# A change to a kernel

A Trainium2 kernel in Tile for eight cores. Each change is traced through the code before it is run; then its result is given, and at the end why.

## The inputs

From the reference program:

~~~python
D_MODEL = 1024
BATCH = 1
SEQ = 1024
DEPTH = 1
GRID_W = 64
CTX_LEN = 256
RET_HEADS = 4
RET_DV = D_MODEL // (2 * RET_HEADS)
RET_DK = RET_DV // 2
HG_HEADS = 4
HG_DV = D_MODEL // (2 * HG_HEADS)
HG_DK = HG_DV
RET_QK_W = RET_HEADS * RET_DK
RET_V_W = RET_HEADS * RET_DV
HG_K_W = HG_HEADS * HG_DK
HG_V_W = HG_HEADS * HG_DV
PROJ_WIDTHS = (RET_QK_W, RET_QK_W, RET_V_W, RET_V_W, HG_K_W, HG_K_W, HG_K_W, HG_V_W, HG_V_W)
PROJ_W = sum(PROJ_WIDTHS)
CHUNK = 64
ROPE_BASE = 10000.0
EPS = 1e-6
N_EXPERTS = 32
TOP_K = 4
D_FF = D_MODEL
SWIGLU_LIMIT = 7.0
SWIGLU_ALPHA = 1.702
MOE_BLOCK = 128
kernel_name = "hybrid_retention_hgrn2_moe_dit"
_drawn_inputs = setup_float32
def setup_float32(seed: int = 0) -> dict:
    key = jax.random.key(0)
    ks = jax.random.split(key, 20)
    f32 = jnp.float32
    sd = D_MODEL ** -0.5
    nrm = lambda k, s: jax.random.normal(k, s, f32)
    return {
        "x": nrm(ks[0], (BATCH, SEQ, D_MODEL)),
        "c": nrm(ks[1], (BATCH, D_MODEL)),
        "ctx": nrm(ks[2], (BATCH, CTX_LEN, D_MODEL)),
        "c_ctx": nrm(ks[3], (D_MODEL,)),
        "w_ada": nrm(ks[4], (DEPTH, D_MODEL, 6 * D_MODEL)) * sd,
        "b_ada": nrm(ks[5], (DEPTH, 6 * D_MODEL)) * 0.02,
        "norm_mix_w": 1.0 + 0.02 * nrm(ks[6], (DEPTH, D_MODEL)),
        "norm_ffn_w": 1.0 + 0.02 * nrm(ks[7], (DEPTH, D_MODEL)),
        "w_in": nrm(ks[8], (DEPTH, D_MODEL, PROJ_W)) * sd,
        "w_out": nrm(ks[9], (DEPTH, D_MODEL, D_MODEL)) * sd,
        "hg_lb": nrm(ks[10], (DEPTH + 1, 2, HG_K_W)) * 0.5,
        "hg_norm_w": 1.0 + 0.02 * nrm(ks[11], (DEPTH, HG_DV)),
        "router_w": nrm(ks[12], (DEPTH, D_MODEL, N_EXPERTS)) * sd,
        "router_b": nrm(ks[13], (DEPTH, N_EXPERTS)) * 0.01,
        "w1": nrm(ks[14], (DEPTH, N_EXPERTS, D_MODEL, 2 * D_FF)) * sd,
        "b1": nrm(ks[15], (DEPTH, N_EXPERTS, 2 * D_FF)) * 0.02,
        "w2": nrm(ks[16], (DEPTH, N_EXPERTS, D_FF, D_MODEL)) * (D_FF ** -0.5),
        "b2": nrm(ks[17], (DEPTH, N_EXPERTS, D_MODEL)) * 0.02,
        "norm_final_w": 1.0 + 0.02 * nrm(ks[18], (D_MODEL,)),
    }
def setup_float32(seed=0):
    import zlib
    import numpy as np
    out = dict(_drawn_inputs(seed))
    spreads = {}
    factors = {'hg_lb': 2.714,
     'hg_norm_w': 2.982,
     'router_b': 2.855,
     'b1': 6.587,
     'b2': 8.0,
     'norm_final_w': 2.874}
    for name, (base, spread) in spreads.items():
        noise = np.random.default_rng([zlib.crc32(name.encode()), seed]).standard_normal(out[name].shape)
        drawn = base * np.exp(spread * noise) if base else spread * noise
        out[name] = jnp.asarray(drawn.astype(out[name].dtype))
    for name, factor in factors.items():
        out[name] = (out[name] * factor).astype(out[name].dtype)
    return out
def setup_inputs():
    return {k: jnp.asarray(v).astype(jnp.bfloat16) for k, v in setup_float32(0).items()}
~~~

## The kernel

This version passes the check below. Parts that the changes do not touch are left out, as marked.

~~~python
import contextlib
import numpy as np
import ml_dtypes
import concourse.bass as bass
import concourse.tile as tile
from concourse import mybir
from concourse.kernels.custom_comms.mesh import (
    tile_mesh_allgather_device,
    tile_mesh_alltoall_device,
    tile_mesh_reducescatter_device,
)
BF = mybir.dt.bfloat16
F32 = mybir.dt.float32
I32 = mybir.dt.int32
U16 = mybir.dt.uint16
U32 = mybir.dt.uint32
ACT = mybir.ActivationFunctionType
OP = mybir.AluOpType
AX = mybir.AxisListType
GROUPS = [list(range(8))]
DEBUG = False
P = 128
D = 1024
CAP = 256
BIG = 8192.0
EPS = 1e-6
LB_FLOOR = 4.54e-5
def input_shard_spec():
    return {
        "w_ada": (None, None, ("core_a", "core_b", "hbm")),
        "b_ada": (None, ("core_a", "core_b", "hbm")),
        "w1": (None, None, None, None),
    }
def _tables():
    bf = ml_dtypes.bfloat16
    ident = np.eye(P, dtype=np.float32)
    anti = ident[::-1].copy()
    ia = np.stack([ident, anti]).astype(bf)
    n_freq = 16
    inv = 10000.0 ** (-np.arange(n_freq, dtype=np.float64) / n_freq)
    t = np.arange(1024)
    row, col = t // 64, t % 64
    ang = np.concatenate([row[:, None] * inv, col[:, None] * inv], axis=-1)
    cos, sin = np.cos(ang).T, np.sin(ang).T
    cosT = np.concatenate([cos, cos, cos, cos], 0)
    sinT = np.concatenate([-sin, sin, -sin, sin], 0)
    rope = np.zeros((2, P, 2, 1024), np.float32)
    for d in range(2):
        rope[d, :, 0] = cosT[:, ::-1] if d else cosT
        rope[d, :, 1] = sinT[:, ::-1] if d else sinT
    perm = np.zeros((P, P), np.float32)
    for m in range(P):
        perm[(m // 64) * 64 + (m % 64 + 32) % 64, m] = 1.0
    ksel = np.zeros((P, P), np.float32)
    for i in range(64):
        ksel[64 + i, i] = 1.0
    dec = np.zeros((8, P, 256), np.float32)
    cols = np.zeros((8, P, 8), np.float32)
    for pid in range(8):
        hd, dr = pid // 2, pid % 2
        lg = np.log1p(-(2.0 ** ((-6.0 if dr else -5.0) - 2.0 * hd)))
        s = np.arange(P)[:, None]
        tt = np.arange(P)[None, :]
        dec[pid, :, :P] = np.where(tt >= s, np.exp(lg * (tt - s)), 0.0) * 64 ** -0.5
        dec[pid, :, P:] = np.exp(lg * (np.arange(P) + 1))[None, :]
        cols[pid, :, 0] = np.exp(lg * (127 - np.arange(P))) * 64 ** -0.5
        cols[pid, :, 1] = np.exp(lg * (255 - np.arange(P))) * 64 ** -0.5
        cols[pid, :, 2] = np.exp(lg * 128)
        for j in range(4):
            cols[pid, :, 3 + j] = 4 * pid + j
        cols[pid, :, 7] = pid
    lt = np.triu(np.ones((P, P), np.float32), 1)
    consts = np.concatenate(
        [ident, anti, perm, ksel, lt, np.ones((P, P), np.float32),
         np.tile(np.arange(CAP, dtype=np.float32), (P, 1))], axis=1).astype(bf)
    causal = np.tile(np.triu(np.ones((P, P), np.uint16))[:, None, :], (1, 4, 1))
# ... lines 77 to 89 left out
def kernel(tc, ins, outs):
    nc = tc.nc
    pid = nc.partition_id()
    dr = pid % 2
    hd = pid // 2
    T = {k: nc.inline_tensor(v, name="tab_" + k) for k, v in _tables().items()}
    w1, w2 = ins["w1"], ins["w2"]
    part = nc.dram_tensor("moe_part", [1024 + P, D], BF)
    vall_d = nc.dram_tensor("v_all", [1024 + P, D], BF)
    ada_d = nc.dram_tensor("ada_all", [2, 8, 768], F32)
    ada_rows = ada_d[:, :, :].rearrange("w r f -> w (r f)")
    def dbg(name, ap, dt=F32):
        if DEBUG:
            shp = list(ap.shape)
            t = nc.dram_tensor("dbg_" + name, shp, dt)
            nc.sync.dma_start(out=t[tuple(slice(None) for _ in shp)], in_=ap)
    with (
        tc.sbuf_pool(name="keep", bufs=1) as keep,
        tc.sbuf_pool(name="wring", bufs=1) as wring,
        tc.psum_pool(name="psum", bufs=8) as psum,
        contextlib.ExitStack() as stack,
    ):
        def ps32(shape=None):
            return psum.tile([P, 512], F32, tag="ps", name="ps")
        def ps16():
            return psum.tile([P, 1024], BF, tag="ps", name="psb")
        cst = keep.tile([P, 6 * P + CAP], BF, name="cst")
        ident, anti, perm, ksel, ltri, ones = (cst[:, i * P:(i + 1) * P] for i in range(6))
        iota = cst[:, 6 * P:6 * P + CAP]
        cols = keep.tile([P, 8], F32, name="cols")
        meta = keep.tile([P, 64], F32, name="meta")
        trow = keep.tile([P, 8, 2], BF, name="trow")
        SYNC = mybir.DependencyInfo(mybir.DependencyClass.Sync, mybir.DependencyReason.DATA)
        pieces = []
        def w_dma(dst, src, after=None):
            r = nc.sync.dma_start(out=dst, in_=src)
            prev = after if after is not None else (pieces[-2] if len(pieces) > 1 else None)
            if prev is not None:
                tc.add_manual_dep(r.ins, prev.ins.name, SYNC, reason="paced weight stream")
            pieces.append(r)
        def load_w1(e, pool, after=None):
            a = pool.tile([P, 8, 2048], BF, tag="w1", name="w1t", bufs=2 if pool is wring else 1)
            src = w1[0, bass.ds(e, 1)].rearrange("o (k p) f -> p (o k) f", p=P)
            for q in range(4):
                w_dma(a[:, 2 * q:2 * q + 2], src[:, 2 * q:2 * q + 2], after if q == 0 else None)
            return a
        def load_w2(e, pool):
            b = pool.tile([P, 8, 1024], BF, tag="w2", name="w2t")
            src = w2[0, bass.ds(e, 1)].rearrange("o (k p) f -> p (o k) f", p=P)
            for q in range(2):
                w_dma(b[:, 4 * q:4 * q + 4], src[:, 4 * q:4 * q + 4])
            return b
        zero = keep.tile([P, 512], BF, name="zero")
        nc.scalar.preload_act_table_set("natural_log_exp_and_others")
        nc.gpsimd.memset(zero[:], 0.0)
        late_ctx = contextlib.ExitStack()
        stack.enter_context(late_ctx)
        with tc.sbuf_pool(name="mix", bufs=1) as mix, contextlib.ExitStack() as ctx:
            recv = mix.tile([P, 8, 384], BF, name="recv")
# ... lines 149 to 152 left out
            ct = pa.tile([P, 2, 8], BF, name="ct")
            nc.sync.dma_start(out=ct[:, 0, :], in_=ins["c"][0, :].rearrange("(p k) -> p k", p=P))
            nc.sync.dma_start(out=ct[:, 1, :], in_=ins["c_ctx"][:].rearrange("(p k) -> p k", p=P))
            wada = pa.tile([P, 8, 1280], BF, name="wada", tag="wu")[:, :, 0:768]
            wsrc = ins["w_ada"][0].rearrange("(p k) n -> p k n", p=P)
            for i in range(2):
                nc.sync.dma_start(out=wada[:, 4 * i:4 * i + 4], in_=wsrc[:, 4 * i:4 * i + 4])
            bada = pa.tile([2, 768], BF, name="bada")
            for i in range(2):
                nc.scalar.dma_start(out=bada[i:i + 1, :], in_=ins["b_ada"][:, :])
            ia = pa.tile([P, P], BF, name="ia")
            nc.scalar.dma_start(out=ia[:], in_=T["ia"][bass.ds(dr, 1)].rearrange("o p c -> (o p) c"))
            xs = []
            for i in range(10):
                xt = px.tile([P, D], BF, name=f"xt{i}")
                if i < 2:
                    src = ins["ctx"][0, bass.ds(i * P + dr * ((1 - 2 * i) * P), P), :]
                else:
                    j = i - 2
                    src = ins["x"][0, bass.ds(j * P + dr * ((7 - 2 * j) * P), P), :]
                nc.sync.dma_start(out=xt[:], in_=src)
                xs.append(xt)
            nc.gpsimd.dma_start(out=cst[:], in_=T["consts"][:, :])
            wt = pa.tile([P, 8, 768], BF, name="wt")
# ... lines 177 to 179 left out
            for o, n, off in wcols:
                nc.sync.dma_start(
                    out=wt[:, :, o:o + n],
                    in_=ins["w_in"][0, :, bass.ds(off, n)].rearrange("(k p) n -> p k n", p=P))
            nw = pa.tile([P, 8], BF, name="nw")
            hlb = pa.tile([P, 2], BF, name="hlb")
            hgn = mix.tile([P, 1], BF, name="hgn")
            with nc.allow_non_contiguous_dma(reason="column layout of a vector"):
                nc.gpsimd.dma_start(out=nw[:], in_=ins["norm_mix_w"][0, :].rearrange("(k p) -> p k", p=P))
                for i in range(2):
                    nc.gpsimd.dma_start(
                        out=hlb[:, i:i + 1],
                        in_=ins["hg_lb"][i, bass.ds(dr, 1), bass.ds(hd * 128, 128)].rearrange("o p -> p o"))
                nc.gpsimd.dma_start(out=hgn[:], in_=ins["hg_norm_w"][:, :].rearrange("o p -> p o"))
            nc.gpsimd.dma_start(out=cols[:], in_=T["cols"][bass.ds(pid, 1)].rearrange("o p c -> (o p) c"))
            rope = base.tile([P, 2, 1024], BF, name="rope")
            dec = base.tile([P, 256], BF, name="dec")
            causal = base.tile([P, 4, P], U16, name="causal")
            ce = pa.tile([P, 16], F32, name="ce")
# ... lines 199 to 202 left out
            cs = pa.tile([P, 2, 8], BF, name="cs")
            nc.vector.tensor_tensor(cs[:].rearrange("p a k -> p (a k)"), ce[:], ctf, OP.mult)
            mine = pa.tile([P, 768], F32, name="mine", tag="mine")[0:2, :]
# ... lines 206 to 210 left out
            for j in range(2):
                nc.vector.tensor_tensor(mine[:, j * 384:(j + 1) * 384], pts[j][:2, :384],
                                        bada[:, j * 384:(j + 1) * 384], OP.add)
            tile_mesh_allgather_device(tc, ada_d[:, :, :], mine, "R p f -> S p R f", replica_groups=GROUPS)
            a16 = pa.tile([16, 2, P], F32, name="a16")
            for w in range(2):
                nc.gpsimd.dma_start(out=a16[:, w, :], in_=ada_rows[w, 0:2 * D].rearrange("(a p) -> a p", p=P))
            idf = pa.tile([16, 16], F32, name="idf")
            nc.gpsimd.tensor_copy(idf[:], ident[:16, :16])
            pt = ps32()
            for w in range(2):
                nc.tensor.transpose(pt[:, w * 16:(w + 1) * 16], a16[:, w, :], idf[:])
            pv = pt[:, 0:32].rearrange("p (w a) -> p a w", w=2)
            sh1 = pa.tile([P, 8, 2], F32, name="sh1")
            a1 = pa.tile([P, 8, 2], F32, name="a1")
            got_ada = nc.vector.tensor_copy(sh1[:], pv[:, 0:8, :])
            nc.vector.tensor_scalar(a1[:], pv[:, 8:16, :], 1.0, None, OP.add)
            nc.vector.tensor_tensor(a1[:], a1[:], nw[:].unsqueeze(2).to_broadcast([P, 8, 2]), OP.mult)
            nc.sync.dma_start(out=rope[:], in_=T["rope"][bass.ds(dr, 1)].rearrange("o p a t -> (o p) a t"))
            nc.sync.dma_start(out=dec[:], in_=T["dec"][bass.ds(pid, 1)].rearrange("o p c -> (o p) c"))
            nc.sync.dma_start(out=causal[:], in_=T["causal"][:, :, :])
            nc.sync.dma_start(out=meta[:], in_=T["meta"][:, :])
            nc.sync.dma_start(out=trow[:], in_=T["trow"][:, :, :])
            wt1 = [load_w1(4 * pid, wring, after=got_ada)]
            wt2 = [load_w2(4 * pid, wring)]
            wt1.append(load_w1(4 * pid + 1, wring))
            for c in range(2):
                nc.sync.dma_start(out=part[:, c * 512:(c + 1) * 512].rearrange("(a p) f -> p a f", p=P),
                                  in_=zero[:].unsqueeze(1).to_broadcast([P, 9, 512]))
                nc.sync.dma_start(out=vall_d[1024:1024 + P, c * 512:(c + 1) * 512], in_=zero[:])
            lbc = base.tile([P, 4], F32, name="lbc")
            nc.vector.tensor_tensor(lbc[:, 0:1], hlb[:, 1:2], hlb[:, 0:1], OP.subtract)
# ... lines 243 to 248 left out
            ss = pa.tile([P, 10], F32, name="ss")
            rs = pa.tile([P, 10], F32, name="rs")
            epsc = keep.tile([P, 1], F32, name="epsc")
            nc.vector.memset(epsc[:], EPS)
            uT = pa.tile([P, 8, 1280], BF, name="uT", tag="wu")
# ... lines 254 to 256 left out
            for gi, (c0, nch) in enumerate(groups):
# ... lines 258 to 262 left out
                for c in range(c0, c0 + nch):
                    jr = px.tile([P, P], BF, name=f"jr{c}")
# ... lines 265 to 282 left out
            qk = base.tile([P, 1280], BF, name="qk")
            hq = base.tile([P, 1024], BF, name="hq")
            sig = base.tile([P, 1280], F32, name="sig")
            slot = [i + dr * (7 - 2 * i) for i in range(8)]
            def sigmoid(dst, src):
                nc.scalar.activation(out=dst, in_=src, func=ACT.Exp, scale=-1.0)
                nc.scalar.activation(out=dst, in_=dst, func=ACT.Ln, bias=1.0)
                nc.scalar.activation(out=dst, in_=dst, func=ACT.Exp, scale=-1.0)
            def project(o, gi):
# ... lines 292 to 299 left out
                elif o == 1:
                    sq = pa.tile([P, 768], F32, name="sq", tag="mine")
# ... lines 302 to 305 left out
            def project_tok(c):
                pt = ps32()
                nn = 384 if c > 1 else 256
                for k in range(8):
                    nc.tensor.matmul(pt[:, :nn], uT[:, k, c * P:(c + 1) * P], wt[:, k, 384:384 + nn],
                                     start=k == 0, stop=k == 7)
                nc.vector.tensor_copy(vt[:, c, :], pt[:, :256])
                if c > 1:
                    sg = pa.tile([P, P], F32, name="sg", tag="sg", bufs=1)
                    sigmoid(sg[:], pt[:, 256:384])
                    nc.vector.tensor_tensor(send[:, bass.ds(slot[c - 2], 1), 256:384].rearrange("p o f -> p (o f)"),
                                            pt[:, 256:384], sg[:], OP.mult)
# ... lines 318 to 327 left out
            kk = p2.tile([P, 1280], BF, name="kk")
# ... lines 329 to 331 left out
            b = p2.tile([P, 1280], F32, name="b")
            nc.vector.tensor_tensor_scan(b[:], ones[:, 0:1].to_broadcast([P, 1280]), la[:], 0.0, OP.mult, OP.add)
            vt = p2.tile([P, 10, 256], BF, name="vt")
            send = p2.tile([P, 8, 384], BF, name="send")
# ... lines 336 to 339 left out
            def etile():
                return p2.tile([P, 1024], F32, name="et", tag="et", bufs=2)
            def xtile():
                return p2.tile([P, 1024], BF, name="xe", tag="xe", bufs=2)
            qh = p2.tile([P, 1024], BF, name="qh")
            kh = p2.tile([P, 1280], BF, name="kh")
            nb = p2.tile([P, 8], F32, name="nb")
            dcy = p2.tile([P, 8], F32, name="dcy")
# ... lines 348 to 362 left out
            khT = p2.tile([P, 10, P], BF, name="khT")
            lev = {}
            for li, m in enumerate((64, 32, 16)):
                e = etile()
                v4 = lambda a: a.rearrange("p (g two m) -> p g two m", two=2, m=m)
                G = 512 // m
# ... lines 369 to 373 left out
                tm = p2.tile([P, 1024], BF, name=f"lev{m}")
# ... lines 375 to 382 left out
            q0 = p2.tile([P, 1024], BF, name="q0")
            k0 = p2.tile([P, 1024], BF, name="k0")
# ... lines 385 to 394 left out
            for c in range(10):
                dstp = pt if c < 8 else pt2
                nc.tensor.transpose(dstp[:, (c % 8) * P:(c % 8 + 1) * P], kh[:, c * P:(c + 1) * P], ident)
            nc.scalar.copy(khT[:, 0:8, :].rearrange("p c f -> p (c f)"), pt[:])
            nc.vector.tensor_copy(khT[:, 8:10, :].rearrange("p c f -> p (c f)"), pt2[:, 0:256])
            qkr = p2.tile([P, 1280], BF, name="qkr")
            for i in range(2):
                pt = ps32()
                nc.tensor.matmul(pt[:], perm, qk[:, 256 + i * 512:768 + i * 512], start=True, stop=True)
                rt = p2.tile([P, 512], BF, name="rt", tag="rt", bufs=1)
                rt2 = p2.tile([P, 512], BF, name="rt2", tag="rt2", bufs=1)
# ... lines 406 to 410 left out
            krT = p2.tile([64, 1024], BF, name="krT")
            qdT = p2.tile([64, 1024], BF, name="qdT")
# ... lines 413 to 416 left out
            nc.gpsimd.tensor_tensor(qdT[:].rearrange("p (c t) -> p c t", c=8),
                                    qkr[:64, 256:1280].rearrange("p (c t) -> p c t", c=8),
                                    dec[:64, P:2 * P].unsqueeze(1).to_broadcast([64, 8, P]), OP.mult)
            ktok = p2.tile([P, 10, 64], BF, name="ktok")
            pt = ps16()
            pt2 = ps16()
            for c in range(10):
                dstp = pt if c < 8 else pt2
                nc.tensor.transpose(dstp[:, (c % 8) * P:(c % 8 + 1) * P], qkr[:, c * P:(c + 1) * P], ident)
            v3 = pt[:].rearrange("p (c f) -> p c f", c=8)
            v32 = pt2[:].rearrange("p (c f) -> p c f", c=8)
# ... lines 428 to 432 left out
            hlat = late.tile([P, D], F32, name="hlat")
            g2r = late.tile([P, D], F32, name="g2r")
            gT = late.tile([32, 8, P], F32, name="gT", tag="gT")
            xn = late.tile([P, 2, D], BF, name="xn", tag="xn")
            xo, nff = xn[:, 0, :], xn[:, 1, :]
            nc.sync.dma_start(out=xo, in_=ins["x"][0, bass.ds(pid * P, P), :])
            nc.sync.dma_start(out=nff, in_=ins["norm_ffn_w"][0:1, :].partition_broadcast(P))
            rw = late.tile([P, 8, 32], BF, name="rw")
            nc.sync.dma_start(out=rw[:], in_=ins["router_w"][0].rearrange("(k p) e -> p k e", p=P))
            rb = late.tile([P, 32], BF, name="rb")
            nc.sync.dma_start(out=rb[:], in_=ins["router_b"][0:1, :].partition_broadcast(P))
            def row(t, v):
                nc.sync.dma_start(out=t[:], in_=ada_rows[0:1, v * D:(v + 1) * D].partition_broadcast(P))
            g1r = late.tile([P, D], F32, name="g1r", tag="r0")
            sh2r = late.tile([P, D], F32, name="sh2r", tag="r1")
            a2r = late.tile([P, D], F32, name="a2r", tag="r2")
# ... lines 449 to 454 left out
            rhs = late.tile([P, 5, 8, 6], BF, name="rhs")
# ... lines 456 to 459 left out
            idf32 = late.tile([P, P], F32, name="idf32")
            nc.gpsimd.tensor_copy(idf32[:], ident)
            on32 = late.tile([P, 32], F32, name="on32")
            nc.gpsimd.memset(on32[:], 1.0)
            br = late.tile([64, P], BF, name="br")
            nc.sync.dma_start(out=br[:], in_=ins["b1"][0, bass.ds(4 * pid, 4), :].rearrange("o (a p) -> (o a) p", p=P))
            bc4 = late.tile([P, 4, 16], F32, name="bc4")
            NL = CAP // P
            pr = p2.tile([P, 8, P], BF, name="pr")
            ph = p2.tile([P, 8, P], BF, name="ph")
            nc.gpsimd.memset(ph[:], 0.0)
            for i in range(2):
                pt = ps32()
                for c in range(4):
                    cc = (4 * i + c) * P
                    nc.tensor.matmul(pt[:, c * P:(c + 1) * P], k0[:, cc:cc + P], q0[:, cc:cc + P],
                                     start=True, stop=True)
                for m in (16, 32, 64):
                    for c in range(4):
                        cc = (4 * i + c) * P
                        for g in range(64 // m):
                            o = 2 * m * g
                            nc.tensor.matmul(pt[o:o + m, c * P + o + m:c * P + o + 2 * m],
                                             lev[m][:, cc + o:cc + o + m], lev[m][:, cc + o + m:cc + o + 2 * m],
                                             start=True, stop=True, skip_group_check=True)
                nc.vector.copy_predicated(ph[:, 4 * i:4 * i + 4, :], causal[:], pt[:].rearrange("p (c t) -> p c t", c=4))
                pt = ps32()
                for c in range(4):
                    cc = (4 * i + c) * P
                    nc.tensor.matmul(pt[:, c * P:(c + 1) * P], krT[:, cc:cc + P], qkr[:64, 256 + cc:256 + cc + P],
                                     start=True, stop=True)
                nc.vector.tensor_tensor(pr[:, 4 * i:4 * i + 4, :], pt[:].rearrange("p (c t) -> p c t", c=4),
                                        dec[:, 0:P].unsqueeze(1).to_broadcast([P, 4, P]), OP.mult)
            sr = p2.tile([64, P], F32, name="sr")
            sh = p2.tile([P, P], F32, name="sh")
# ... lines 495 to 502 left out
            for c in range(8):
                srb = p2.tile([64, P], BF, name="srb", tag="srb", bufs=2)
                shb = p2.tile([P, P], BF, name="shb", tag="shb", bufs=2)
# ... lines 506 to 521 left out
            dbg("send", send[:], BF)
            tile_mesh_alltoall_device(tc, recv[:], send[:], "R p S f -> S p R f", replica_groups=GROUPS)
            ctx.close()
            wring2 = late_ctx.enter_context(tc.sbuf_pool(name="wring2", bufs=1, side="right", reuse_waits="tile"))
            with tc.sbuf_pool(name="pb", bufs=1, reuse_waits="tile") as pb:
                wout = pb.tile([P, 8, D], BF, name="wout")
                nc.sync.dma_start(out=wout[:], in_=ins["w_out"][0].rearrange("(k p) n -> p k n", p=P))
                pt = ps16()
                nc.tensor.transpose(pt[:, 0:64], br[:], ident[:64, :64])
                nc.vector.tensor_copy(bc4[:].rearrange("p e a -> p (e a)"), pt[:, 0:64])
                nc.vector.tensor_scalar(bc4[:, :, 8:16], bc4[:, :, 8:16], 1.0, None, OP.add)
                ss8 = pb.tile([P, 8], F32, name="ss8")
                pos_ = []
                got_recv = None
                for i in range(2):
                    po = ps32()
                    r_ = nc.tensor.matmul(po[:], ident, recv[:, 4 * i:4 * i + 4:2, 0:256], start=True, stop=False)
                    got_recv = got_recv or r_
                    nc.tensor.matmul(po[:], anti, recv[:, 4 * i + 1:4 * i + 4:2, 0:256], start=False, stop=True)
                    sq = pb.tile([P, 512], F32, name="sq", tag="sqb", bufs=1)
# ... lines 542 to 548 left out
                m1 = pb.tile([P, 2, 4, P], F32, name="m1", tag="m1")
                for i in range(2):
                    nc.vector.tensor_tensor(
                        m1[:, :, 2 * i:2 * i + 2, :].rearrange("p y h f -> p h y f"),
                        pos_[i][:].rearrange("p (h y f) -> p h y f", h=2, y=2),
                        ss8[:, 4 * i:4 * i + 4].rearrange("p (h y) -> p h y", y=2).unsqueeze(3).to_broadcast([P, 2, 2, P]), OP.mult)
                m = pb.tile([P, 2, 4, P], BF, name="m", tag="mv")
                nc.vector.tensor_tensor(m[:, 0], m1[:, 0], recv[:, 0:8:2, 256:384], OP.mult)
# ... lines 557 to 559 left out
                for k in range(8):
                    nc.tensor.transpose(pt[:, k * P:(k + 1) * P], mf[:, k, :], ident)
                mT = pb.tile([P, 8, P], BF, name="mT", tag="mT")
                nc.scalar.copy(mT[:, 0:4, :].rearrange("p k t -> p (k t)"), pt[:, 0:512])
                nc.vector.tensor_scalar(mT[:, 4:8, :].rearrange("p k t -> p (k t)"), pt[:, 512:1024], hgn[:], None, OP.mult)
                wt2.append(load_w2(4 * pid + 1, wring2))
                tc.add_manual_dep(pieces[-2].ins, got_recv.ins.name, SYNC, reason="behind the exchange")
                wt1.append(load_w1(4 * pid + 2, wring2))
                hs2 = pb.tile([P, 2], F32, name="hs2")
                for j in range(2):
                    js = slice(j * 512, (j + 1) * 512)
                    py = ps32()
                    for k in range(8):
                        nc.tensor.matmul(py[:], mT[:, k, :], wout[:, k, js], start=k == 0, stop=k == 7)
                    nc.vector.tensor_tensor(hlat[:, js], py[:], g1r[:, js], OP.mult)
                    nc.vector.tensor_tensor(hlat[:, js], hlat[:, js], xo[:, js], OP.add)
                    jk = ps32()
                    nc.scalar.activation(out=jk[:, 0:512], in_=hlat[:, js], func=ACT.Square, accum_out=hs2[:, j:j + 1])
                vf = pb.tile([P, D], F32, name="vf", tag="m1")
                nc.vector.tensor_tensor(vf[:], hlat[:], a2r[:], OP.mult)
                rs2 = pb.tile([P, 1], F32, name="rs2")
                nc.vector.tensor_tensor(rs2[:], hs2[:, 0:1], hs2[:, 1:2], OP.add)
                nc.scalar.activation(out=rs2[:], in_=rs2[:], func=ACT.Ln, scale=1.0 / D, bias=epsc[:])
                nc.scalar.activation(out=rs2[:], in_=rs2[:], func=ACT.Exp, scale=-0.5)
                v = pb.tile([P, D], BF, name="v", tag="mv")
                for j in range(2):
                    js = slice(j * 512, (j + 1) * 512)
                    nc.vector.scalar_tensor_tensor(v[:, js], vf[:, js], rs2[:], sh2r[:, js], OP.mult, OP.add)
                dbg("v", v[:], BF)
                tile_mesh_allgather_device(tc, vall_d[0:1024, :], v[:], "R p f -> S (R p) f", replica_groups=GROUPS)
                pt = ps16()
                for k in range(8):
                    nc.tensor.transpose(pt[:, k * P:(k + 1) * P], v[:, k * P:(k + 1) * P], ident)
                vT = pb.tile([P, 8, P], BF, name="vT", tag="mT")
                nc.scalar.copy(vT[:].rearrange("p k t -> p (k t)"), pt[:])
# ... lines 595 to 597 left out
                lg = pb.tile([P, 32], F32, name="lg")
                nc.vector.tensor_tensor(lg[:], pl[:, 0:32], rb[:], OP.add)
                dbg("lg", lg[:])
                m8 = pb.tile([P, 8], F32, name="m8")
                nc.vector.max(m8[:], lg[:])
                lm = pb.tile([P, 32], F32, name="lm")
                nm = pb.tile([P, 1], F32, name="nm")
                nc.vector.tensor_scalar(nm[:], m8[:, 0:1], -1.0, None, OP.mult)
                nc.scalar.activation(out=lm[:], in_=lg[:], func=ACT.Exp, bias=nm[:])
                tc.keep_in_program_order(nc.scalar.preload_act_table_set("sigmoid_and_others"))
                gs = pb.tile([P, 1], F32, name="gs")
                ge = pb.tile([P, 32], F32, name="ge")
                nc.vector.scalar_tensor_tensor(ge[:], lg[:], m8[:, 3:4], lm[:], OP.is_ge, OP.mult, accum_out=gs[:])
                nc.vector.reciprocal(gs[:], gs[:])
                gmine = pb.tile([P, 32], F32, name="gmine")
# ... lines 613 to 615 left out
                gmT = pb.tile([32, P], F32, name="gmT")
                nc.vector.tensor_copy(gmT[:], ptg[:32, 0:P])
                tile_mesh_allgather_device(tc, gT[:], gmT[:], "R p f -> S p R f", replica_groups=GROUPS, stream="gate")
                b2t = pb.tile([32, D], BF, name="b2t")
                nc.gpsimd.dma_start(out=b2t[:], in_=ins["b2"][0])
                gl4 = g1r[:].bitcast(BF).rearrange("p (a h n) -> p a h n", a=4, h=2)
                ys4 = sh2r[:].bitcast(BF).rearrange("p (h n) -> p h n", h=NL)
# ... lines 623 to 627 left out
                gh = pb.tile([32, 2, P], BF, name="gh")
                nc.vector.tensor_copy(gh[:, 0, :], gmT[:])
                nc.vector.tensor_tensor(gh[:, 1, :], gmT[:], gh[:, 0, :], OP.subtract)
                for j in range(2):
                    js = slice(j * 512, (j + 1) * 512)
                    pq = ps32()
                    for z in range(2):
                        nc.tensor.matmul(pq[:], gh[:, z, :], b2t[:, js], start=z == 0, stop=z == 1)
                    t5 = pb.tile([P, 512], F32, name="t5", tag="t5", bufs=1)
                    nc.vector.tensor_tensor(t5[:], pq[:], g2r[:, js], OP.mult)
                    nc.vector.tensor_tensor(hlat[:, js], hlat[:, js], t5[:], OP.add)
        with tc.sbuf_pool(name="pc", bufs=1, reuse_waits="tile") as pc:
            pg = ps32()
            for i in range(8):
                nc.tensor.transpose(pg[:, i * 32:(i + 1) * 32], gT[:, i, :], idf32[:32, :32])
            mkb = pc.tile([P, 8, 32], BF, name="mkb")
            got_g = nc.vector.tensor_scalar(mkb[:].rearrange("p b e -> p (b e)"), pg[:, 0:256], 0.0, None, OP.is_gt)
            wt2.append(load_w2(4 * pid + 2, pc))
            tc.add_manual_dep(pieces[-2].ins, got_g.ins.name, SYNC, reason="behind the gates")
            gall = pc.tile([P, 8, 32], F32, name="gall")
            nc.scalar.copy(gall[:].rearrange("p b e -> p (b e)"), pg[:, 0:256])
            inv = pc.tile([P, 8, 32], F32, name="inv")
# ... lines 650 to 659 left out
            posb = pc.tile([P, 8, 32], F32, name="posb")
            nc.vector.tensor_tensor(posb[:].rearrange("p b e -> p (b e)"), inv[:].rearrange("p b e -> p (b e)"),
                                    pp[:, 0:256], OP.add)
            cnt = pc.tile([P, 32], F32, name="cnt")
            nc.scalar.copy(cnt[:], pcn[:, 0:32])
            rp4 = pc.tile([P, 8, 4], F32, name="rp4")
            nc.vector.tensor_copy(rp4[:], posb[:, :, bass.ds(4 * pid, 4)])
            gc4 = pc.tile([P, 4, 8], F32, name="gc4")
            nc.vector.tensor_copy(gc4[:].rearrange("p e b -> p b e"), gall[:, :, bass.ds(4 * pid, 4)])
            nc.vector.tensor_copy(rhs[:, 0:4, :, 2], gc4[:])
            nc.vector.tensor_tensor(rhs[:, 0:4, :, 3], gc4[:], rhs[:, 0:4, :, 2], OP.subtract)
            nf = pc.tile([P, 16], F32, name="nf")
            ni = pc.tile([P, 16], I32, name="ni")
            nc.vector.tensor_scalar(nf[:, 0:4], cnt[:, bass.ds(4 * pid, 4)], 1.0, float(CAP), OP.max, OP.min)
            nc.vector.tensor_scalar(nf[:, 4:8], nf[:, 0:4], float(P), 511.0, OP.is_gt, OP.mult)
            nc.vector.tensor_scalar(nf[:, 4:8], nf[:, 4:8], 1.0, None, OP.add)
            nc.vector.tensor_copy(ni[:, 0:8], nf[:, 0:8])
            CE = [mybir.EngineType.PE, mybir.EngineType.DVE, mybir.EngineType.Activation]
# ... lines 678 to 681 left out
            def lists(i, cols_):
# ... lines 683 to 690 left out
                li = pc.tile([P, NL, 3], F32, name="li", tag="li", bufs=3)
                nc.vector.tensor_reduce(li[:].rearrange("p h a -> p (h a)"),
                                        pi[:, 0:6 * NL].rearrange("p (h two) -> p h two", two=2), AX.X, OP.add)
                tr = pc.tile([P, NL], F32, name="tr", tag="tr", bufs=2)
                nc.vector.tensor_scalar(tr[:], li[:, :, 2], meta[:, 34:35], meta[:, 33:34], OP.mult, OP.add)
                ix = pc.tile([P, NL], I32, name="ix", tag="ix", bufs=5)
                nc.vector.tensor_tensor(ix[:], li[:, :, 0], tr[:], OP.add)
                xgs = []
                for hf in range(NL):
                    xg = pc.tile([P, D], BF, name="xg", tag="xg", bufs=8)
# ... lines 701 to 703 left out
                gcol = pc.tile([P, NL], F32, name="gcol", tag="gcol", bufs=5)
                nc.scalar.copy(gcol[:], li[:, :, 1])
                return gcol, ix, xgs
            def shapes(i, n, n2):
                regs = {}
                for eng, kinds in ((nc.tensor, (0, 1)), (nc.vector, (0,)), (nc.scalar, (0, 1))):
                    for kd in kinds:
                        r = eng.shape_register(2 * i + kd)
                        eng.move_shape([r], [((1, n if kd == 0 else n2),)])
                        regs[(eng, kd)] = r
                return regs
            def transposed(xgs):
                xT = pc.tile([P, 8, CAP], BF, name="xT", tag="xT", bufs=1)
                for hf, xg in enumerate(xgs):
                    pt = ps16()
                    for k in range(8):
                        nc.tensor.transpose(pt[:, k * P:(k + 1) * P], xg[:, k * P:(k + 1) * P], ident)
                    pv = pt[:].rearrange("p (k t) -> p k t", k=8)
                    nc.scalar.copy(xT[:, 0:4, hf * P:(hf + 1) * P], pv[:, 0:4])
                    nc.vector.tensor_copy(xT[:, 4:8, hf * P:(hf + 1) * P], pv[:, 4:8])
                return xT
            def ffn1(bc, xT, w1t, regs, hooks={}):
                rt, rv, ra = regs[(nc.tensor, 0)], regs[(nc.vector, 0)], regs[(nc.scalar, 0)]
                act = pc.tile([P, 8, CAP], BF, name="act", tag="act", bufs=1)
                for f in range(8):
                    h, b = f % 2, (f // 2) % 2
                    pgl = ps32()
                    for z in range(2):
                        o = pgl[:, z * CAP:(z + 1) * CAP].shape_from_register(rt)
                        for k in range(8):
                            nc.tensor.matmul(o, w1t[:, k, z * D + f * P:z * D + (f + 1) * P],
                                             xT[:, k, :].shape_from_register(rt), start=k == 0, stop=k == 7)
                    g, l, s = gbuf[b], lbuf[b], sbuf_[b]
                    nc.vector.tensor_scalar(g[:, h, :].shape_from_register(rv), pgl[:, 0:CAP].shape_from_register(rv),
                                            bc[:, f:f + 1], 7.0, OP.add, OP.min)
                    nc.scalar.activation(out=s[:, h, :].shape_from_register(ra), in_=g[:, h, :].shape_from_register(ra),
                                         func=ACT.Sigmoid, scale=1.702)
                    nc.vector.tensor_scalar(l[:, h, :].shape_from_register(rv), pgl[:, CAP:2 * CAP].shape_from_register(rv),
                                            bc[:, 8 + f:9 + f], 8.0, OP.add, OP.min)
                    if h == 1:
                        fl = lambda t: t.rearrange("p h n -> p (h n)")
                        a2 = act[:, f - 1:f + 1, :].rearrange("p h n -> p (h n)")
                        nc.vector.scalar_tensor_tensor(a2, fl(l), -6.0, fl(g), OP.max, OP.mult)
                        nc.vector.tensor_tensor(a2, a2, fl(s), OP.mult)
                    if f in hooks:
                        hooks[f]()
                return act
            def ffn2(act, gcol, ix, w2t, regs):
                pys = [[ps32() for j in range(2)] for hf in range(NL)]
                def dyn(ap, eng, hf):
                    kd = 1 if hf else 2
                    return ap.shape_from_register(regs[(eng, kd)]) if (eng, kd) in regs else ap
                for hf in range(NL):
                    for f in range(8):
                        for j in range(2):
                            nc.tensor.matmul(dyn(pys[hf][j][:], nc.tensor, hf), act[:, f, hf * P:(hf + 1) * P],
                                             dyn(w2t[:, f, j * 512:(j + 1) * 512], nc.tensor, hf), start=f == 0, stop=f == 7)
                for hf in range(NL):
                    ys = ysb[hf]
                    for j in range(2):
                        nc.scalar.activation(out=dyn(ys[:, j * 512:(j + 1) * 512], nc.scalar, hf),
                                             in_=dyn(pys[hf][j][:], nc.scalar, hf), func=ACT.Copy, scale=gcol[:, hf:hf + 1])
                    nc.gpsimd.indirect_dma_start(out=part[:, :],
                                                 out_offset=bass.IndirectOffsetOnAxis(ap=ix[:, hf:hf + 1].bitcast(U32), axis=0),
                                                 in_=ys, in_offset=None, compute_op=OP.add)
            tmp = pc.tile([P, 32], F32, name="tmp")
            nov = pc.tile([P, 32], F32, name="nov")
            oend = pc.tile([P, 32], F32, name="oend")
            obase = pc.tile([P, 32], F32, name="obase")
            totov = pc.tile([P, 1], I32, name="totov")
            rank = pc.tile([P, 1], F32, name="rank")
            def overflow_tables():
# ... lines 776 to 782 left out
                ld = pc.tile([P, 8], F32, name="ld")
                own = pc.tile([P, 4], F32, name="own")
                r8 = pc.tile([P, 8], F32, name="r8")
                nc.vector.tensor_scalar(tmp[:], cnt[:], float(CAP), None, OP.min)
                nc.vector.tensor_reduce(ld[:], tmp[:].rearrange("p (r e) -> p r e", e=4), AX.X, OP.add)
                nc.vector.scalar_tensor_tensor(ld[:], ld[:], 8.0, meta[:, 0:8], OP.mult, OP.add)
                nc.vector.tensor_copy(own[:, 0:1], ld[:, bass.ds(pid, 1)])
                nc.vector.tensor_scalar(r8[:], ld[:], own[:, 0:1], None, OP.is_lt)
                nc.vector.tensor_reduce(rank[:], r8[:], AX.X, OP.add)
            def overflow(base):
                o = pc.tile([P, 1], F32, name="oid", tag="oid", bufs=1)
                nc.vector.tensor_scalar(o[:], rank[:], float(base), None, OP.add)
                oh = pc.tile([P, 32], F32, name="oh", tag="oh", bufs=1)
                nc.vector.tensor_scalar(tmp[:], obase[:], o[:], None, OP.is_le)
                nc.vector.scalar_tensor_tensor(oh[:], oend[:], o[:], tmp[:], OP.is_gt, OP.mult)
                st = pc.tile([P, 4], F32, name="st", tag="st", bufs=1)
                t2 = pc.tile([P, 32], F32, name="t2", tag="t2", bufs=1)
# ... lines 800 to 817 left out
                sm = pc.tile([P, 1], F32, name="sm", tag="sm", bufs=1)
# ... lines 819 to 821 left out
                t3 = a2r[:, 512:768].rearrange("p (b e) -> p b e", e=32)
                ohb = oh[:].unsqueeze(1).to_broadcast([P, 8, 32])
                rp = pc.tile([P, 8], F32, name="rp", tag="rp", bufs=1)
                gc = pc.tile([P, 8], F32, name="gc", tag="gc", bufs=1)
# ... lines 826 to 831 left out
                nc.vector.tensor_tensor(rhs[:, 4, :, 3], gc[:], rhs[:, 4, :, 2], OP.subtract)
                e = nc.values_load(ni[0:1, 10:11], engines=[mybir.EngineType.SP, mybir.EngineType.Pool], min_val=0, max_val=31)
                bro = pc.tile([16, P], BF, name="bro", tag="bro", bufs=1)
                nc.gpsimd.dma_start(out=bro[:], in_=ins["b1"][0, bass.ds(e, 1), :].rearrange("o (a p) -> (o a) p", p=P))
                return e, bro, rp
            def overflow_list(bro, rp):
                pt = ps16()
                nc.tensor.transpose(pt[:, 0:16], bro[:], ident[:16, :16])
                bc = pc.tile([P, 16], F32, name="bco", tag="bco", bufs=1)
                nc.vector.tensor_copy(bc[:], pt[:, 0:16])
                nc.vector.tensor_scalar(bc[:, 8:16], bc[:, 8:16], 1.0, None, OP.add)
                ls = lists(4, [rp[:, bl:bl + 1] for bl in range(8)])
                return bc, ls
            def overflow_regs():
                n = nc.values_load(ni[0:1, 8:9], engines=CE, min_val=1, max_val=CAP)
                n2 = nc.values_load(ni[0:1, 9:10], engines=CE, min_val=1, max_val=512)
                n3 = nc.values_load(ni[0:1, 11:12], engines=CE, min_val=1, max_val=512)
                regs = shapes(4, n, n2)
                for eng in (nc.tensor, nc.scalar):
                    r = eng.shape_register(12)
                    eng.move_shape([r], [((1, n3),)])
                    regs[(eng, 2)] = r
                return regs
            def own_list(i):
                ls = lists(i, [rp4[:, bl, i:i + 1] for bl in range(8)])
                n = nc.values_load(ni[0:1, i:i + 1], engines=CE, min_val=1, max_val=CAP)
                n2 = nc.values_load(ni[0:1, 4 + i:5 + i], engines=CE, min_val=1, max_val=512)
                return ls, shapes(i, n, n2)
            L = [own_list(0)]
            xT = transposed(L[0][0][2])
            L.append(own_list(1))
            ovs = []
            def ov_first():
                overflow_tables()
                ovs.extend(overflow(0))
            hooks = [{0: lambda: L.append(own_list(2)), 2: lambda: L.append(own_list(3))}, {1: ov_first},
                     {3: lambda: ovs.append(overflow_list(ovs[1], ovs[2]))}, {}]
            for i in range(4):
                (gcol, ix, _), regs = L[i]
                act = ffn1(bc4[:, i, :], xT, wt1[i], regs, hooks[i])
                if i == 0:
                    wt1.append(load_w1(4 * pid + 3, wring))
                if i == 1:
                    ow1 = load_w1(ovs[0], wring)
                xT = transposed(L[i + 1][0][2] if i < 3 else ovs[3][1][2])
                ffn2(act, gcol, ix, wt2[i], regs)
                if i == 0:
                    wt2.append(load_w2(4 * pid + 3, wring))
                if i == 1:
                    ow2 = load_w2(ovs[0], wring2)
            bc, (gcol, ix, xgs) = ovs[3]
            nov_own = nc.values_load(ni[0:1, 12:13], min_val=0, max_val=1)
            with tc.If(nov_own > 0):
                regs = overflow_regs()
                ffn2(ffn1(bc, xT, ow1, regs), gcol, ix, ow2, regs)
            tot = nc.values_load(totov[0:1, 0:1], min_val=0, max_val=32)
            with tc.If(tot > 8):
                e2, bro, rp = overflow(8)
                bc, (gcol, ix, xgs) = overflow_list(bro, rp)
                regs = overflow_regs()
                w = load_w1(e2, wring)
                ow2 = load_w2(e2, wring2)
                ffn2(ffn1(bc, transposed(xgs), w, regs), gcol, ix, ow2, regs)
        tc.keep_in_program_order(nc.scalar.preload_act_table_set("natural_log_exp_and_others"))
        with tc.sbuf_pool(name="pe", bufs=1) as pe:
            yr = pe.tile([P, 8, D], BF, name="yr")
            tile_mesh_alltoall_device(tc, yr[:], part[0:1024, :], "R (S p) f -> S p R f", replica_groups=GROUPS)
            nfw = pe.tile([P, D], BF, name="nfw")
            nc.sync.dma_start(out=nfw[:], in_=ins["norm_final_w"][:].unsqueeze(0).partition_broadcast(P))
            fs = pe.tile([P, 2], F32, name="fs")
            fo = pe.tile([P, D], BF, name="fo")
            for j in range(2):
                js = slice(j * 512, (j + 1) * 512)
                t4 = pe.tile([P, 512], F32, name="t4", tag="t4", bufs=2)
                py = ps32()
                for r in range(8):
                    nc.tensor.matmul(py[:], ident, yr[:, r, js], start=r == 0, stop=r == 7)
                nc.vector.tensor_tensor(t4[:], g2r[:, js], py[:], OP.mult)
                nc.vector.tensor_tensor(hlat[:, js], hlat[:, js], t4[:], OP.add)
                jk = pe.tile([P, 512], BF, name="jk", tag="jkc", bufs=2)
                nc.scalar.activation(out=jk[:], in_=hlat[:, js], func=ACT.Square, accum_out=fs[:, j:j + 1])
            fr = pe.tile([P, 1], F32, name="fr")
            nc.vector.tensor_tensor(fr[:], fs[:, 0:1], fs[:, 1:2], OP.add)
            nc.scalar.activation(out=fr[:], in_=fr[:], func=ACT.Ln, scale=1.0 / D, bias=epsc[:])
            nc.scalar.activation(out=fr[:], in_=fr[:], func=ACT.Exp, scale=-0.5)
            nc.vector.scalar_tensor_tensor(fo[:], hlat[:], fr[:], nfw[:], OP.mult, OP.mult)
            fall = pe.tile([P, 8, D], BF, name="fall")
            tile_mesh_allgather_device(tc, fall[:], fo[:], "R p f -> S p R f", replica_groups=GROUPS)
            nc.sync.dma_start(out=outs[0][0].rearrange("(r p) f -> p r f", r=8), in_=fall[:])
~~~

## The check

Each version is built for the chip and then run in the instruction-level simulator with its race detector on. The run must end, and the outputs must be finite and agree with the reference within bounds. A version can fail by a data race, a semaphore race, a deadlock, NaN or inf, wrong values, a read of memory that it has not written, or a refusal by the build. The simulator fills memory that was never written with NaN and refuses most reads of bytes that still belong to an earlier tile. Tile gives a tile its slot at its first write; tiles of one tag take their slots in the order in which the code first writes them, while other ready work may be reordered; a deadlock over slots is found when the kernel is built. The race detector takes semaphore waits and drains, with what follows from them, as order. Queue order serves between TensorE's matmuls and transposes, except in the row-tile case below; on another engine it does not order a compute instruction's write after an earlier compute instruction's read, whatever the distance. It also counts as data races, when nothing orders them, two engines on one PSUM bank and 32-partition quadrant, reads included; two matmuls from different row tiles of one tiling mode into one bank and quadrant; and two Pool instructions in which different Q7 cores both read or both write the same 16 partitions, the cores being counted from each operand's start partition. A wait on an engine's compute instruction covers its earlier compute instructions. Most reads of SBUF or PSUM bytes last written under another tensor's name are refused, padding included.

## Change 1, to the kernel above

~~~diff
--- before.py
+++ after.py
@@ -4,10 +4,10 @@
 import concourse.bass as bass
 import concourse.tile as tile
 from concourse import mybir
+from concourse.libnrt import PhysicalAddress, get_dma_mask_from_physical, logical_to_physical_core_id
 from concourse.kernels.custom_comms.mesh import (
     tile_mesh_allgather_device,
     tile_mesh_alltoall_device,
-    tile_mesh_reducescatter_device,
 )
 BF = mybir.dt.bfloat16
 F32 = mybir.dt.float32
@@ -892,29 +892,46 @@
                 w = load_w1(e2, wring)
                 ow2 = load_w2(e2, wring2)
                 ffn2(ffn1(bc, transposed(xgs), w, regs), gcol, ix, ow2, regs)
-        tc.keep_in_program_order(nc.scalar.preload_act_table_set("natural_log_exp_and_others"))
         with tc.sbuf_pool(name="pe", bufs=1) as pe:
-            yr = pe.tile([P, 8, D], BF, name="yr")
-            tile_mesh_alltoall_device(tc, yr[:], part[0:1024, :], "R (S p) f -> S p R f", replica_groups=GROUPS)
             nfw = pe.tile([P, D], BF, name="nfw")
-            nc.sync.dma_start(out=nfw[:], in_=ins["norm_final_w"][:].unsqueeze(0).partition_broadcast(P))
+            nfw_in = nc.sync.dma_start(out=nfw[:], in_=ins["norm_final_w"][:].unsqueeze(0).partition_broadcast(P))
+            pre = nc.scalar.preload_act_table_set("natural_log_exp_and_others")
+            tc.add_manual_dep(pre.ins, nfw_in.ins.name, SYNC, reason="table switch behind the experts")
             fs = pe.tile([P, 2], F32, name="fs")
             fo = pe.tile([P, D], BF, name="fo")
+            yr = [pe.tile([P, 8, 512], BF, name=f"yr{j}") for j in range(2)]
+            with tc.collective(replica_groups=GROUPS, shared_outs=[y[:] for y in yr], sems=2) as cc:
+                incs = [cc.remote_dma_broadcast_einops(yr[j][:], part[0:1024, j * 512:(j + 1) * 512], remote_sem=cc.sems[j],
+                                                       rearrange="R (S p) f -> S p R f") for j in range(2)]
+                for j in range(2):
+                    cc.wait_inc(cc.sems[j], incs[j], acquire=[yr[j][:]])
             for j in range(2):
                 js = slice(j * 512, (j + 1) * 512)
                 t4 = pe.tile([P, 512], F32, name="t4", tag="t4", bufs=2)
                 py = ps32()
                 for r in range(8):
-                    nc.tensor.matmul(py[:], ident, yr[:, r, js], start=r == 0, stop=r == 7)
+                    nc.tensor.matmul(py[:], ident, yr[j][:, r, :], start=r == 0, stop=r == 7)
                 nc.vector.tensor_tensor(t4[:], g2r[:, js], py[:], OP.mult)
                 nc.vector.tensor_tensor(hlat[:, js], hlat[:, js], t4[:], OP.add)
                 jk = pe.tile([P, 512], BF, name="jk", tag="jkc", bufs=2)
                 nc.scalar.activation(out=jk[:], in_=hlat[:, js], func=ACT.Square, accum_out=fs[:, j:j + 1])
+            nc.vector.tensor_tensor(hlat[:], hlat[:], nfw[:], OP.mult)
             fr = pe.tile([P, 1], F32, name="fr")
             nc.vector.tensor_tensor(fr[:], fs[:, 0:1], fs[:, 1:2], OP.add)
             nc.scalar.activation(out=fr[:], in_=fr[:], func=ACT.Ln, scale=1.0 / D, bias=epsc[:])
             nc.scalar.activation(out=fr[:], in_=fr[:], func=ACT.Exp, scale=-0.5)
-            nc.vector.scalar_tensor_tensor(fo[:], hlat[:], fr[:], nfw[:], OP.mult, OP.mult)
+            nc.vector.tensor_scalar(fo[:], hlat[:], fr[:], None, OP.mult)
             fall = pe.tile([P, 8, D], BF, name="fall")
-            tile_mesh_allgather_device(tc, fall[:], fo[:], "R p f -> S p R f", replica_groups=GROUPS)
-            nc.sync.dma_start(out=outs[0][0].rearrange("(r p) f -> p r f", r=8), in_=fall[:])
+            with tc.collective(replica_groups=GROUPS, shared_outs=[fall[:]], sems=1) as cc:
+                for arm in tc.SwitchCoreId([mybir.EngineType.Pool]):
+                    rank = arm.logical % 8
+                    node = arm.node_id_4
+                    phys = [logical_to_physical_core_id(arm.logical - rank + r, node) for r in range(8)]
+                    masks = [get_dma_mask_from_physical(p, phys[0]) for p in phys]
+                    to = PhysicalAddress.from_phys(phys[0])
+                    cc.remote_dma(fall[:, rank, :], fo[:], remote_sem=cc.sems[0], pid=to.pnc, routing_id=to.rid,
+                                  dma_engine_mask=masks[rank])
+                    if rank == 0:
+                        cc.wait_inc(cc.sems[0], sum(bin(m).count("1") for m in masks), acquire=[fall[:]])
+            with tc.If(pid == 0):
+                nc.sync.dma_start(out=outs[0][0].rearrange("(r p) f -> p r f", r=8), in_=fall[:])
~~~

### Trace

1. The hunks in order.
   - Imports: three address helpers come in, and the unused `tile_mesh_reducescatter_device` goes out.
   - The table preload moves behind the `nfw` load with a Sync dependency, instead of `keep_in_program_order`.
   - `yr` [P, 8, 1024] becomes two tiles [P, 8, 512], filled by an open-coded collective with two semaphores.
   - The matmul operand becomes `yr[j][:, r, :]`.
   - `hlat` is multiplied by `nfw` in place, and the last step becomes a `tensor_scalar`.
   - The final allgather becomes a gather to rank 0 through `SwitchCoreId`, with one semaphore.
   - The store to `outs` sits under `tc.If(pid == 0)`.

2. Imports. Does anything still call the removed name? The printed body calls only `tile_mesh_allgather_device` and `tile_mesh_alltoall_device`. A call in the omitted lines cannot be ruled out from here, but the printed exchanges already cover ada, send, v, gT, part and fo.

3. The preload. `pre = nc.scalar.preload_act_table_set(...)` then `tc.add_manual_dep(pre.ins, nfw_in.ins.name, SYNC, ...)`. The argument order is that of `w_dma`: the later instruction first, the name of the earlier one second. `nfw` is the first tile written in `pe`, whose pool comes after `pc`, so its DMA waits for the space it takes. Could the preload land between expert `Sigmoid` calls, or after `Ln`? The Trainium skill says a missing function gives a wrong, smooth result, but that a pass of the compiler back end places a load before every activation needing one. A badly placed preload therefore costs time, not values. Is there a cycle? `nfw_in` reads an input and needs no scalar result made after `pre`. No cycle is formed.

4. Space in `pe`, per partition. Before: `yr` 16 KiB, `nfw` 2, `fo` 2, `t4` 2 x 2, `jk` 2 x 1, `fall` 16. After: the two `yr` tiles are 8 x 512 x 2 = 8 KiB each, 16 in all, and the rest is unchanged. There is no growth. Each tag has bufs=1 or 2 as before, so no new slot wait appears.

5. The first exchange. `incs = [cc.remote_dma_broadcast_einops(yr[j][:], part[0:1024, j * 512:(j + 1) * 512], remote_sem=cc.sems[j], rearrange="R (S p) f -> S p R f") ...]`. For j=0 the columns are 0..511 and for j=1 512..1023. With S=8 and p=128, S*p = 1024 rows. Rank R sends rows S*128..S*128+127 to core S, into `yr[j][:, R, :]` of shape [128, 512]. For R=0, S=3 that is rows 384..511 to slice 0 of core 3; for R=7, S=7 it is rows 896..1023 to slice 7. This is the pattern string of the removed all-to-all.
   - Can the wait on half 0 be met by increments of half 1? The Trainium skill warns that two in-flight DMAs sharing a semaphore can satisfy a wait early. Here each half has `cc.sems[j]`, and the wait takes `incs[j]` of its own transfer.
   - Are the destinations ready on the peers? `shared_outs=[y[:] for y in yr]` names both tiles to the collective, which carries the ready handshake.
   - Is `part` complete? Its writers are the zero fill and the `indirect_dma_start` accumulations, and the new read names the same tensor, so the tracked dependency covers them. The overflow accumulations lie inside the `tc.If` blocks, which precede in program order.
   The reads of `yr[j]` by the matmuls come after `wait_inc(..., acquire=[yr[j][:]])`, under the same names.

6. The sums. For j=0, r runs 0..7 with `ident` as stationary operand and [128, 512] as moving operand; the output is 512 fp32 = 2 KiB, one bank, start at r=0 and stop at r=7. j=1 takes another `ps` tile. These are full-array matmuls, with no row tiles. `t4` reads only one PSUM input, `py`. `Square` reads `hlat[:, js]` and leaves `fs[:, j]`.

7. The moved multiply. `nc.vector.tensor_tensor(hlat[:], hlat[:], nfw[:], OP.mult)` overwrites what the two `Square` activations read on another engine. Does it spoil the sum of squares? It comes after both in the code, and Tile records the write-after-read against each `Square`, so VectorE waits for ScalarE. The fr chain is Ln(mean + eps), then Exp(-0.5 x), both unaffected. Then `fo = hlat * fr`, giving h * nfw * fr, the same product as before in fp32 with one rounding to bf16. Input and output of the in-place multiply are the same addresses with two SBUF inputs starting at partition 0; `tensor_tensor` has no two-port mode, so overlap across halves does not arise.

8. The gather. Each arm computes `rank = arm.logical % 8`, `phys[r]` for r=0..7, and `masks[r]` from phys[r] to phys[0]. Rank 0 writes `fall[:, 0, :]` on phys[0]; rank 4 writes `fall[:, 4, :]`; rank 7 writes `fall[:, 7, :]`. Eight slices of [128, 1024] bf16 are disjoint and fill `fall`. `fo[:]` matches in shape and dtype, and its read follows the `tensor_scalar` write through tracking.
   - Does the count fit? Each sender passes `dma_engine_mask=masks[rank]`, and rank 0 waits for the sum of set bits over all eight masks. The Trainium skill says each participating engine posts one strongly ordered increment after its data. If the masked transfer posts one per engine in the mask, the total is exactly the sum, and the wait can pass only when all eight senders have fully landed. A padded 16 per sender would exceed the sum and let the wait pass early. The mask and the popcount are built from the same list, and nothing printed adds an excess.
   - Can different increments meet the wait? Only these eight transfers use `cc.sems[0]` of this collective, and the full total is required. No later `wait_inc` uses it.

9. Ranks 1 to 7 do not wait. Does anything there read `fall`? Only the store under `tc.If(pid == 0)`, which they skip. Their copy of `fall` is neither written by a peer nor read. On core 0, the Pool arm holds the wait with `acquire=[fall[:]]`, and the SP store follows with Tile's dependency on `fall`. Could ranks 1 to 7 free `fo` while the send still reads it? `fo` is the tracked source of `cc.remote_dma`, and nothing writes that space afterwards.

10. The removed allgather's waits. It made all cores wait for all `fo` slices; their only consumer was the local store, now on core 0 alone. Rank 0 needs the other seven to arrive at the send, and they need the ready signal of rank 0's `fall`. Rank 0 gives that before waiting on `cc.sems[0]`, so no circular wait appears.

11. The store. `tc.If(pid == 0)` uses an equality where the other conditions use `>`; `pid` is the same value that already forms register expressions such as `pid % 2`. Core 0 writes all 1024 rows: r=0..7, p=0..127. Does the check want the output from every core? Previously every core wrote the same full `outs[0]`. If each core's private copy were compared, cores 1 to 7 would hold unwritten bytes. The printed lines do not say which copy is read. This remains open, as the main outside risk.

12. Weighing. Values, slots, banks and space close. The riskiest new access is the store's read of `fall`, closed by `cc.wait_inc(cc.sems[0], sum(bin(m).count("1") for m in masks), acquire=[fall[:]])`. What remains are the per-core output question and the equality condition, neither of which shows a failure in the printed lines. The forecast is that the version will pass.

Verdict before the run: it passes the check (chance of passing: 70 in 100).

### Result

The version passed the check.

## Why change 1 passed

A near version read memory that it had not written, or went out of bounds:

~~~text
concourse.bass_interp.WorkerFailure: Worker process crashed during simulation: 3 (exit code 1), 5 (exit code 1), 7 (exit code 1), 8 (exit code 1)
Worker 3 raised RuntimeError: Attempt to read data for sbuf tensor fall_3461 (id: 264) accessed memory that's potentially conflicting with
- t5_1217 (line 636, id: 162)
- gcol_1322 (line 704, id: 184)
- xg_1417 (line 700, 
~~~

From that version to this one:

~~~diff
--- before.py
+++ after.py
@@ -934,3 +934,4 @@
                     if rank == 0:
                         cc.wait_inc(cc.sems[0], sum(bin(m).count("1") for m in masks), acquire=[fall[:]])
-            nc.sync.dma_start(out=outs[0][0].rearrange("(r p) f -> p r f", r=8), in_=fall[:])
+            with tc.If(pid == 0):
+                nc.sync.dma_start(out=outs[0][0].rearrange("(r p) f -> p r f", r=8), in_=fall[:])
~~~

The easiest place to break is the final store. Every core's collective fills only one buffer: each arm sends to `phys[0]`, so only rank 0's `fall` gains data, and only rank 0's arm declares the count, under `if rank == 0:`.

`cc.wait_inc` itself holds no engine by default. It makes this core's later reads of `fall` wait for the announced count. On core 0 the SP store therefore waits for the sum of the mask bits over the eight senders.

On the other cores no data ever lands in `fall`, so any read there is wrong whatever it waits for. `with tc.If(pid == 0):` keeps the store off those cores.

The near version differs only in lacking that guard. Its workers 3, 5, 7 and 8 crashed, and worker 3 was reading `fall_3461` over bytes that last belonged to `t5_1217`, `gcol_1322` and `xg_1417`, freed tiles whose space `pe` took over. The rule comes from the check: most reads of SBUF or PSUM bytes last written under another tensor's name are refused.

The halved exchange holds because each half has its own `cc.sems[j]`, and the matmuls read `yr[j]` named in `acquire=`.

On a chip. No chip run of this version is shown, and a pass in the simulator leaves that open.

The trace in hindsight. The forecast was right. Step 9 decided it: cores 1 to 7 neither receive nor read `fall`, since the store sits under `tc.If(pid == 0)`. Step 9 is false in "the Pool arm holds the wait": `wait_inc` executes nothing by default, and the later store of `fall` waits. Step 10 leans on the same idea in "before waiting on `cc.sems[0]`"; Pool does not wait there, so that point needs no ordering. Step 5's ready handshake and step 8's increments per mask bit rested on builder behaviour not printed. The result settles step 11's doubts: the equality condition builds, and leaving the other cores' outputs unwritten is accepted. Step 12 named the `wait_inc` line for the store; it closes core 0 only, and the guard closes the other seven cores.

To carry over. When an allgather becomes a gather to one rank, check that every later read of the destination runs only on that rank, because a count declared in one rank's arm puts no data into the other cores' buffers.
